# A change to a kernel

A Trainium2 kernel in Tile. Each change is traced through the code before it is run; then its result is given, and at the end why.

## The inputs

From the reference program:

~~~python
D_MODEL = 1024
BATCH = 1
SEQ = 256
DEPTH = 2
DEC_BATCH = 1
DEC_SEQ = 256
PAST_LEN = 128
GRID_W = 64
HEAD_DIM = 64
A_HEADS = D_MODEL // 256
A_V_DIM = 2 * HEAD_DIM
A_WIDTH = A_HEADS * A_V_DIM
B_HEADS = D_MODEL // 128
B_WIDTH = B_HEADS * HEAD_DIM
AB_IN = 3 * A_WIDTH + 3 * B_WIDTH
C_HEADS = D_MODEL // HEAD_DIM
C_KV_HEADS = C_HEADS // 4
C_GROUP = C_HEADS // C_KV_HEADS
C_IN = (C_HEADS + 2 * C_KV_HEADS) * HEAD_DIM
ROPE_AXIS_DIM = HEAD_DIM // 2
ROPE_THETA = 10000.0
NA_ROWS_MAX = 8
NA_COLS = 16
Q_BLOCK = 128
D_FF = 2816
NORM_EPS = 1e-6
N_EVEN = (DEPTH + 1) // 2
N_ODD = DEPTH // 2
kernel_name = 'hybrid_diff_na_axial_gqa_macaron_encoder'
_drawn_inputs = setup_inputs
def setup_inputs(seed: int = 0) -> dict:
    key = jax.random.key(seed)
    keys = jax.random.split(key, 32)
    def nrm(i, shape, scale):
        return scale * jax.random.normal(keys[i], shape, jnp.float32)
    def gain(i, shape):
        return 1.0 + 0.02 * jax.random.normal(keys[i], shape, jnp.float32)
    return {
        'x_prompt': nrm(0, (BATCH, SEQ, D_MODEL), 1.0),
        'x_sample': nrm(1, (DEC_BATCH, DEC_SEQ, D_MODEL), 1.0),
        'ffn1_norm': gain(2, (DEPTH, D_MODEL)),
        'ffn1_w_gate': nrm(3, (DEPTH, D_MODEL, D_FF), D_MODEL ** -0.5),
        'ffn1_w_up': nrm(4, (DEPTH, D_MODEL, D_FF), D_MODEL ** -0.5),
        'ffn1_w_down': nrm(5, (DEPTH, D_FF, D_MODEL), D_FF ** -0.5),
        'mix_norm': gain(6, (DEPTH, D_MODEL)),
        'ab_w_in': nrm(7, (N_EVEN, D_MODEL, AB_IN), D_MODEL ** -0.5),
        'ab_w_out': nrm(8, (N_EVEN, A_WIDTH + B_WIDTH, D_MODEL), (A_WIDTH + B_WIDTH) ** -0.5),
        'a_q_norm': gain(9, (N_EVEN, HEAD_DIM)),
        'a_k_norm': gain(10, (N_EVEN, HEAD_DIM)),
        'a_lambda_q1': nrm(11, (N_EVEN, HEAD_DIM), 0.1),
        'a_lambda_k1': nrm(12, (N_EVEN, HEAD_DIM), 0.1),
        'a_lambda_q2': nrm(13, (N_EVEN, HEAD_DIM), 0.1),
        'a_lambda_k2': nrm(14, (N_EVEN, HEAD_DIM), 0.1),
        'a_sub_norm': gain(15, (N_EVEN, A_V_DIM)),
        'b_q_norm': gain(16, (N_EVEN, HEAD_DIM)),
        'b_k_norm': gain(17, (N_EVEN, HEAD_DIM)),
        'b_rpb': nrm(18, (N_EVEN, B_HEADS, 2 * NA_ROWS_MAX - 1, 2 * NA_COLS - 1), 0.1),
        'c_w_in': nrm(19, (N_ODD, D_MODEL, C_IN), D_MODEL ** -0.5),
        'c_w_out': nrm(20, (N_ODD, C_HEADS * HEAD_DIM, D_MODEL), (C_HEADS * HEAD_DIM) ** -0.5),
        'c_q_norm': gain(21, (N_ODD, HEAD_DIM)),
        'c_k_norm': gain(22, (N_ODD, HEAD_DIM)),
        'ffn2_norm': gain(23, (DEPTH, D_MODEL)),
        'ffn2_w_gate': nrm(24, (DEPTH, D_MODEL, D_FF), D_MODEL ** -0.5),
        'ffn2_w_up': nrm(25, (DEPTH, D_MODEL, D_FF), D_MODEL ** -0.5),
        'ffn2_w_down': nrm(26, (DEPTH, D_FF, D_MODEL), D_FF ** -0.5),
        'final_norm': gain(27, (DEPTH, D_MODEL)),
    }
def setup_inputs(seed=0):
    import zlib
    import numpy as np
    out = dict(_drawn_inputs(seed))
    spreads = {}
    factors = {'ffn1_norm': 3.925,
     'mix_norm': 2.742,
     'a_q_norm': 4.968,
     'a_k_norm': 4.824,
     'a_lambda_k2': 2.714,
     'a_sub_norm': 5.149,
     'b_q_norm': 8.0,
     'b_k_norm': 8.0,
     'b_rpb': 4.661,
     'c_q_norm': 8.0,
     'c_k_norm': 8.0,
     'ffn2_norm': 5.307}
    for name, (base, spread) in spreads.items():
        noise = np.random.default_rng([zlib.crc32(name.encode()), seed]).standard_normal(out[name].shape)
        drawn = base * np.exp(spread * noise) if base else spread * noise
        out[name] = __import__('jax').numpy.asarray(drawn.astype(out[name].dtype))
    for name, factor in factors.items():
        out[name] = (out[name] * factor).astype(out[name].dtype)
    return out
~~~

## The kernel

This version passes the check below. Parts that the changes do not touch are left out, as marked.

~~~python
import math
from contextlib import ExitStack
import concourse.bass as bass
import concourse.tile as tile
from concourse import mybir
from concourse._compat import with_exitstack
F32 = mybir.dt.float32
F32R = mybir.dt.float32r
AF = mybir.ActivationFunctionType
ALU = mybir.AluOpType
AX = mybir.AxisListType
PSUM = bass.MemoryType.PSUM
P = 128
D = 1024
KC = D // P
T = 512
DFF = 2816
NFC = DFF // P
NH = 2
HF = NFC // NH
EPS = 1e-6
LAMBDA_INIT = 0.8 - 0.6 * math.exp(-0.3 * 0)
STAGES = 6
CST = {}
_n = 0
for _name, _w in (("ident", P), ("gain", 64), ("asub", 1), ("qk", 4), ("lam", 256),
                  ("cq", 64), ("cqs", 64), ("ck", 64), ("cks", 64), ("cos", 128), ("sin", 128)):
    CST[_name] = (_n, _w)
    _n += _w
NCST = _n
NPER = CST["lam"][0]
SIGNAL = 0.13
SLACK = 2.0
BANKS = {"acc": 3, "sc": 2, "tr": 2, "pv": 1}
class Clock:
    def __init__(self):
        self.t = {"pe": 0.0, "act": 0.0, "dve": 0.0, "pool": 0.0}
        self.at = {}
        self.used = {}
        self.rings = {}
    def spans(self, ap):
        pitch = max(ap.ap[0][0], 1)
        lo = ap.offset % pitch
        hi = lo + sum(st * (n - 1) for st, n in ap.ap[1:])
        name = ap.tensor.name
        return [(name, b) for b in range(lo // 128, hi // 128 + 1)]
    def ready(self, *waits):
        t = 0.0
        for w in waits:
            if isinstance(w, tuple):
                key, n = w
                last = self.rings.get(key, [])[-BANKS[key]:]
                last = last[:max(0, n - (BANKS[key] - len(last)))]
                t = max([t] + [self.used.get(name, 0.0) for name in last])
            else:
                t = max([t] + [self.at.get(k, (0.0, None))[0] for k in self.spans(w)])
        return t
    def alloc(self, t, key, bufs):
        ring = self.rings.setdefault(key, [])
        name = t.tensor.name
        if len(ring) >= bufs:
            self.at[name, "slot"] = (self.used.get(ring[-bufs], 0.0), None)
        ring.append(name)
        return t
    def issue(self, eng, cost, outs, ins):
        start = self.t[eng]
        for ap in outs + ins:
            for k in self.spans(ap) + [(ap.tensor.name, "slot")]:
                t, by = self.at.get(k, (0.0, None))
                start = max(start, t if by != eng else 0.0)
        end = start + cost
        self.t[eng] = end
        for ap in outs:
            for k in self.spans(ap):
                self.at[k] = (end + SIGNAL, eng)
        for ap in outs + ins:
            n = ap.tensor.name
            self.used[n] = max(self.used.get(n, 0.0), end + SIGNAL)
class Engine:
    def __init__(self, clock, name, eng):
        self.clock = clock
        self.name = name
        self.eng = eng
    def cost(self, op, out, ins, kw):
        psum = any(a.space == PSUM for a in ins)
        n = 1
        for d in out.shape[1:]:
            n *= d
        if self.name == "pe":
            if op == "transpose":
                return 0.109
            k = 4 if kw["rhs"].dtype == F32 else 1
            return k * max(n, 64) / (2390 if out.shape[0] > 64 else 4500)
        if self.name == "act":
            return (0.05 if psum else 0.093) + n / 1200 + 0.09 * sum(hasattr(v, "tensor") for k, v in kw.items() if k != "in_")
        if self.name == "pool":
            return 0.3 + 0.17 * n if n <= 16 else 0.1 + n / 450
        if op == "tensor_scalar":
            return 0.07 + 0.06 * (len(ins) > 1) + n / (960 if psum else 1920)
        return 0.07 + 0.06 * (op == "scalar_tensor_tensor") + n / 960
    def __getattr__(self, op):
        f = getattr(self.eng, op)
        def call(*args, **kw):
            outs = [args[0]] + ([kw["accum_out"]] if "accum_out" in kw else [])
            ins = [a for a in args[1:] if hasattr(a, "tensor")]
            ins += [a for k, a in kw.items() if hasattr(a, "tensor") and k != "accum_out"]
            size = ins[0] if op == "tensor_reduce" else args[0]
            self.clock.issue(self.name, self.cost(op, size, ins, kw), outs, ins)
            return f(*args, **kw)
        return call
class WeightStream:
    def __init__(self, nc, A, V, G, clock, raw_pool, pool, pieces):
        self.nc = nc
        self.A = A
        self.V = V
        self.G = G
        self.clock = clock
        self.raw_pool = raw_pool
        self.pool = pool
        self.pieces = pieces
        self.raw = {}
        self.ready = {}
        self.n_dma = 0
        self.n_split = 0
        self.n_use = 0
        self.col = 0
    def load_to(self, i):
        while self.n_dma <= min(i, len(self.pieces) - 1):
            src = self.pieces[self.n_dma]
            n = src.shape[1]
            t = self.raw_pool.tile([P, 2048], F32, tag="raw", name=f"raw{self.n_dma}")
            self.nc.sync.dma_start(t[:, :n], src)
            self.raw[self.n_dma] = (t, n)
            self.n_dma += 1
    def load_parts(self, n):
        src = self.pieces[0].rearrange("p (g k f) -> p g k f", g=2, k=n)
        t = self.raw_pool.tile([P, 2048], F32, tag="raw", name="raw0")
        self.raw[0] = (t, 2048)
        self.n_dma = 1
        for i in range(n):
            self.nc.sync.dma_start(t.rearrange("p (g k f) -> p g k f", g=2, k=n)[:, :, i], src[:, :, i])
            yield
    def split_part(self, n, i):
        t, _ = self.raw[0]
        if i == 0:
            hi = self.clock.alloc(self.pool.tile([P, 2048], F32R, tag="wh", name="wh0"), "wh", 3)
            lo = self.clock.alloc(self.pool.tile([P, 2048], F32R, tag="wl", name="wl0"), "wl", 3)
            self.ready[0] = (hi, lo)
            self.n_split = 1
        t, hi, lo = [a.rearrange("p (g k f) -> p g k f", g=2, k=n)[:, :, i] for a in (t, *self.ready[0])]
        self.A.activation(hi, t, AF.Copy)
        self.V.tensor_tensor(lo, t, hi.bitcast(F32), ALU.subtract)
    def split_some(self, i, cols):
        if self.n_split > min(i, len(self.pieces) - 1):
            return False
        k = self.n_split
        self.load_to(k)
        t, n = self.raw[k]
        if self.col == 0:
            hi = self.clock.alloc(self.pool.tile([P, 2048], F32R, tag="wh", name=f"wh{k}"), "wh", 3)
            lo = self.clock.alloc(self.pool.tile([P, 2048], F32R, tag="wl", name=f"wl{k}"), "wl", 3)
            self.ready[k] = (hi, lo)
        hi, lo = self.ready[k]
        c = slice(self.col, min(self.col + cols, n))
        self.A.activation(hi[:, c], t[:, c], AF.Copy)
        eng = self.V
        if cols == 512 and self.clock.t["pool"] <= max(self.clock.t["dve"], self.clock.t["act"]):
            eng = self.G
        eng.tensor_tensor(lo[:, c], t[:, c], hi[:, c].bitcast(F32), ALU.subtract)
        self.col += cols
        if self.col >= n:
            self.col = 0
            self.n_split += 1
            del self.raw[k]
        return True
    def pump(self, i, slices):
        parts = 0
        if self.n_split <= self.n_use:
            parts = -(-(2048 - self.col) // 512)
        if parts >= slices - 2 or max(self.clock.t["act"], self.clock.t["dve"]) <= self.clock.t["pe"]:
            self.split_some(i, 512)
    def split_to(self, i):
        while self.split_some(i, 2048):
            pass
    def next(self, ahead=2):
        i = self.n_use
        self.n_use += 1
        self.split_to(i + ahead)
        self.load_to(i + 4)
        return self.ready.pop(i)
@with_exitstack
def hybrid_trunk_kernel(ctx, tc, x, cst, wgu1, wd1, wgu2, wd2, win_ab, wout_ab, win_c, wout_c, ali, nab, y):
    nc = tc.nc
    clock = Clock()
    V = Engine(clock, "dve", nc.vector)
    A = Engine(clock, "act", nc.scalar)
    G = Engine(clock, "pool", nc.gpsimd)
    PE = Engine(clock, "pe", nc.tensor)
    per = ctx.enter_context(tc.tile_pool(name="per", bufs=1))
    rawp = ctx.enter_context(tc.tile_pool(name="rawp", bufs=2))
    wp = ctx.enter_context(tc.tile_pool(name="wp", bufs=3))
    sm = ctx.enter_context(tc.tile_pool(name="sm", bufs=4))
    acc_p = ctx.enter_context(tc.tile_pool(name="acc_p", bufs=BANKS["acc"], space=PSUM))
    sc_p = ctx.enter_context(tc.tile_pool(name="sc_p", bufs=BANKS["sc"], space=PSUM))
    tr_p = ctx.enter_context(tc.tile_pool(name="tr_p", bufs=BANKS["tr"], space=PSUM))
    pv_p = ctx.enter_context(tc.tile_pool(name="pv_p", bufs=BANKS["pv"], space=PSUM))
    ctx.enter_context(tc.manual_schedule())
    def acc(name):
        return clock.alloc(acc_p.tile([P, T], F32, tag="acc", name=name), "acc", BANKS["acc"])
    def trp(name):
        return clock.alloc(tr_p.tile([P, T], F32, tag="tr", name=name), "tr", BANKS["tr"])
    def scp(name):
        return clock.alloc(sc_p.tile([P, T], F32, tag="sc", name=name), "sc", BANKS["sc"])
    def pvp(name):
        return clock.alloc(pv_p.tile([P, T], F32, tag="pv", name=name), "pv", BANKS["pv"])
    def small(w, name):
        return sm.tile([P, 8], F32, tag=name, name=name)[:, :w]
    pieces = []
    for l in range(2):
        for h in range(NH):
            pieces += [wgu1[l, h * HF + f] for f in range(HF)]
            pieces += [wd1[l, h, d] for d in range(KC)]
        if l == 0:
            pieces += [win_ab[i] for i in range(12)] + [wout_ab[i] for i in range(4)]
        else:
            pieces += [win_c[i] for i in range(6)] + [wout_c[i] for i in range(4)]
        for h in range(NH):
            pieces += [wgu2[l, h * HF + f] for f in range(HF)]
            pieces += [wd2[l, h, d] for d in range(KC)]
    ws = WeightStream(nc, A, V, G, clock, rawp, wp, pieces)
    cs = per.tile([P, NPER], F32, name="cs")
    nc.sync.dma_start(cs, cst[:, :NPER])
    X = per.tile([P, KC, T], F32, name="X")
# ... lines 234 to 239 left out
    def C(name, a=0, b=None):
        o, w = CST[name]
        return cs[:, o + a:o + (w if b is None else b)]
    ident = C("ident")
    def gain(norm, l, c):
        j = (norm * 2 + l) * KC + c
        return C("gain", j, j + 1)
    ones = per.tile([P, P], F32, name="ones")
    V.memset(ones, 1.0)
    mhalf = per.tile([P, 16], F32, name="mhalf")
# ... lines 250 to 254 left out
    def pow_rsqrt(out, var):
        G.tensor_tensor(out, var, mhalf[:, :out.shape[1]], ALU.pow)
    class Norm:
        def __init__(self, gains, finals=None):
            self.gains = gains
            self.finals = finals
        def feed(self, c):
            self.feed_split(c)
            self.feed_squares(c, V)
        def feed_split(self, c):
            if c == 0:
                self.hi = per.tile([P, KC, T], F32R, tag="xh", name="xh")
                self.lo = per.tile([P, KC, T], F32R, tag="xl", name="xl")
                self.sums = [per.tile([P, T], F32, tag=f"sum{i}", name=f"sum{i}")
                             for i in range(1 if self.finals is None else 2)]
            g = self.gains[c]
            A.activation(self.hi[:, c], X[:, c], AF.Identity, scale=g)
            V.scalar_tensor_tensor(self.lo[:, c], in0=X[:, c], scalar=g, in1=self.hi[:, c].bitcast(F32),
                                   op0=ALU.mult, op1=ALU.subtract)
        def feed_squares(self, c, adder, tag="sq"):
            for i, s in enumerate(self.sums):
                sc = 1.0 if i == 0 else self.finals[c]
                if c == 0:
                    A.activation(s, X[:, c], AF.Square, scale=sc)
                else:
                    q = per.tile([P, T], F32, tag=tag, name="sq")
                    A.activation(q, X[:, c], AF.Square, scale=sc)
                    adder.tensor_tensor(s, s, q, ALU.add)
        def stats(self):
# ... lines 284 to 291 left out
            self.r = per.tile([P, 4], F32, tag="r", name="r")
            pow_rsqrt(self.r, m)
            self.s = self.r
            if n == 2:
# ... lines 296 to 303 left out
                self.s = per.tile([P, 4], F32, tag="s", name="s")
                V.tensor_tensor(self.s, q2, self.r, ALU.mult)
        def spread(self, r, pool, tag):
            return self.spread_done(self.spread_start(r), pool, tag)
        def spread_start(self, r):
            dg = per.tile([P, 4, P], F32, tag="sq", name="dg")
            V.tensor_tensor(dg, ident.unsqueeze(1).to_broadcast([P, 4, P]),
                            r.unsqueeze(2).to_broadcast([P, 4, P]), ALU.mult)
            return dg
        def spread_done(self, dg, pool, tag):
            ps = pvp("bc")
            PE.matmul(ps, lhsT=ones, rhs=dg.rearrange("p a b -> p (a b)"), start=True, stop=True)
            out = pool.tile([P, T], F32, tag=tag, name=tag, bufs=1)
            V.tensor_copy(out, ps)
            return out
    def product(ps, terms, first=True, last=True):
        n = len(terms)
        for i, (wh, wl, xh, xl) in enumerate(terms):
            PE.matmul(ps, lhsT=wh, rhs=xh, start=(first and i == 0), stop=False)
            PE.matmul(ps, lhsT=wh, rhs=xl, start=False, stop=False)
            PE.matmul(ps, lhsT=wl, rhs=xh, start=False, stop=(last and i == n - 1))
    def product_t(ps, terms, first=True, last=True):
        n = len(terms)
        for i, (xh, xl, wh, wl) in enumerate(terms):
            PE.matmul(ps, lhsT=xh, rhs=wh, start=(first and i == 0), stop=False)
            PE.matmul(ps, lhsT=xh, rhs=wl, start=False, stop=False)
            PE.matmul(ps, lhsT=xl, rhs=wh, start=False, stop=(last and i == n - 1))
    def ffn(norm, nxt, boundary=None, start=False):
        with tc.tile_pool(name="ffn", bufs=2, reuse_waits="tile") as fp:
            S = None
            for h in range(NH):
                acts = []
                held = []
                for f in range(HF):
# ... lines 338 to 346 left out
                    for g, k in order:
# ... lines 348 to 358 left out
                        if spread:
                            S = norm.spread_done(dg, fp, "S")
# ... lines 361 to 363 left out
                        gs = fp.tile([P, T], F32, tag="gs", name="gs")
                        V.tensor_tensor(gs, gate, S, ALU.mult)
                        sg = fp.tile([P, T], F32, tag="sg", name="sg")
                        A.activation(sg, gs, AF.Silu)
                        us = fp.tile([P, T], F32, tag="us", name="us")
                        V.tensor_tensor(us, up, S, ALU.mult)
                        a32 = fp.tile([P, T], F32, tag="a32", name="a32")
                        V.tensor_tensor(a32, sg, us, ALU.mult)
                        ah = fp.tile([P, T], F32R, tag="ah", name="ah", bufs=HF + 3)
                        al = fp.tile([P, T], F32R, tag="al", name="al", bufs=HF + 3)
# ... lines 374 to 380 left out
                    if boundary is not None and h == 0:
                        if f == 0:
                            dg = norm.spread_start(norm.r)
                        if f == 1:
                            R = norm.spread_done(dg, fp, "R")
# ... lines 386 to 402 left out
    class Last:
        def __init__(self, gains):
            self.gains = gains
            self.s = per.tile([P, T], F32, tag="sum0", name="lsum")
        def feed(self, d):
            if d == 0:
                A.activation(self.s, X[:, d], AF.Square)
            else:
                q = per.tile([P, T], F32, tag="sq", name="sq")
                A.activation(q, X[:, d], AF.Square)
                V.tensor_tensor(self.s, self.s, q, ALU.add)
            A.activation(X[:, d], X[:, d], AF.Identity, scale=self.gains[d])
        def part(self, d, cols):
            q = per.tile([P, T], F32, tag="sq", name="sq")[:, cols]
            A.activation(q, X[:, d, cols], AF.Square)
            V.tensor_tensor(self.s[:, cols], self.s[:, cols], q, ALU.add)
            A.activation(X[:, d, cols], X[:, d, cols], AF.Identity, scale=self.gains[d])
        def mean(self, cols):
            n = (cols.stop - cols.start) // P
            ps = scp("stat")
            for j in range(n):
                PE.matmul(ps[:, j:j + 1], lhsT=self.s[:, cols.start + j * P:cols.start + (j + 1) * P],
                          rhs=ones[:, 0:1], start=True, stop=True)
            m = small(n, "m")
            V.tensor_scalar(m, ps[:, :n], 1.0 / D, EPS, op0=ALU.mult, op1=ALU.add)
            self.r = small(n, "r2")
            pow_rsqrt(self.r, m)
        def spread_start(self, cols):
            n = (cols.stop - cols.start) // P
            self.dg = self.pool.tile([P, 4, P], F32, tag="gs", name="dg")[:, :n]
            V.tensor_tensor(self.dg, ident.unsqueeze(1).to_broadcast([P, n, P]),
                            self.r.unsqueeze(2).to_broadcast([P, n, P]), ALU.mult)
        def spread(self, cols):
            n = cols.stop - cols.start
            self.R = trp("bc")[:, :n]
            PE.matmul(self.R, lhsT=ones, rhs=self.dg.rearrange("p a b -> p (a b)"), start=True, stop=True)
        def put(self, cols, c0, c1):
            n = cols.stop - cols.start
            V.tensor_tensor(X[:, c0:c1, cols], X[:, c0:c1, cols],
                            self.R.unsqueeze(1).to_broadcast([P, c1 - c0, n]), ALU.mult)
            nc.sync.dma_start(y[c0:c1, :, cols].rearrange("c p t -> p c t"), X[:, c0:c1, cols])
    def down_last(acts, last):
        def weights():
            w = ws.next()
            return [a[:, :HF * P].rearrange("p (f d) -> p f d", f=HF) for a in w]
        def term(w, f, cols):
            return [(w[0][:, f], w[1][:, f], acts[f][0][:, cols], acts[f][1][:, cols])]
        def add(d, ps, cols):
            V.scalar_tensor_tensor(X[:, d, cols], in0=ps, scalar=0.5, in1=X[:, d, cols], op0=ALU.mult, op1=ALU.add)
        every = slice(0, T)
        for d in range(KC - 2):
            w = weights()
            ps = acc("dn")
            for f in range(HF):
                product(ps, term(w, f, every), f == 0, f == HF - 1)
            add(d, ps, every)
            last.feed(d)
        w = [weights(), weights()]
        a, b = slice(0, 256), slice(256, T)
        after = {
            (b, 0, 3): [(last.mean, a), (last.spread_start, a)],
            (b, 0, HF - 1): [(last.spread, a)] + [(last.put, a, c, c + 2) for c in range(0, KC, 2)],
            (b, 1, HF - 1): [(last.mean, b), (last.spread_start, b), (last.spread, b)]
                            + [(last.put, b, c, c + 2) for c in range(0, KC, 2)],
        }
        for cols in (a, b):
            for j in range(2):
                ps = acc("dn")[:, :cols.stop - cols.start]
                for f in range(HF):
                    product(ps, term(w[j], f, cols), f == 0, f == HF - 1)
                    if f == HF - 1:
                        add(KC - 2 + j, ps, cols)
                        last.part(KC - 2 + j, cols)
                    for do, *args in after.get((cols, j, f), []):
                        do(*args)
    class Interleave:
        def __init__(self, **buffers):
            self.free = buffers
            self.tasks = []
        def take(self, *names):
            for n in names:
                self.free[n] -= 1
                assert self.free[n] >= 0, n
        def give(self, *names):
            for n in names:
                self.free[n] += 1
        def add(self, gen):
            t = [gen, None, None, None]
            self.tasks.append(t)
            self.run(t)
        def run(self, t):
            r = next(t[0], None)
            if r is None:
                self.tasks.remove(t)
            else:
                t[1:] = r
        def can(self, t):
            return all(self.free[n] > 0 for n in t[2])
        def step(self, force=False):
            for t in sorted([t for t in self.tasks if not t[3]], key=lambda t: t[3] is None):
                busy = clock.t["dve"] - clock.t["pe"]
                if self.can(t) and clock.ready(*t[1]) <= clock.t["pe"] + max(busy, 0) + 0.3:
                    if t[3] is False or busy <= SLACK:
                        self.run(t)
            able = [t for t in self.tasks if self.can(t)]
            for t in able:
                if t[3] and clock.ready(*t[1]) <= clock.t["pe"] + 0.1:
                    self.run(t)
                    return True
            if force:
                assert able, "no task can run"
                self.run(min(able, key=lambda t: clock.ready(*t[1])))
                return True
            return False
        def steps(self):
            while self.step():
                pass
        def need(self, name):
            while self.free[name] <= 0:
                self.step(True)
    def in_proj_group(norm, w, req, stats, il):
        wh, wl = w
        wh = wh.rearrange("p (k n) -> p k n", k=KC)
        wl = wl.rearrange("p (k n) -> p k n", k=KC)
        il.need("acc")
        ps = acc("ip")
        for j in range(2):
            t = 2 * req + j
            cols = slice(t * P, (t + 1) * P)
            for k in range(KC):
                product_t(ps[:, j * 256:(j + 1) * 256], [(norm.hi[:, k, cols], norm.lo[:, k, cols], wh[:, k], wl[:, k])],
                          k == 0, k == KC - 1)
                if k % 4 == 3:
                    ws.pump(ws.n_use + 1, 8 - (4 * req + 2 * j + k // 4))
                    if not (j == 1 and k == KC - 1):
                        il.steps()
        if stats:
            norm.stats()
        return ps
    def out_proj(merged, nxt, il, korder):
        class Out:
            def __init__(self, d, w):
                self.d = d
                self.w = [a.rearrange("p (d k n) -> p d k n", d=2, k=KC) for a in w]
                self.ps = None
                self.left = list(korder)
            def bank(self):
                if not il.tasks:
                    return True
                return il.free["acc"] > 0 and clock.ready(("acc", 1)) <= clock.t["pe"]
            def some(self, n):
                done = 0
                while done < n and self.left and merged.ready(self.left[0]) and (self.ps is not None or self.bank()):
                    k = self.left.pop(0)
                    if self.ps is None:
                        il.need("acc")
                        il.take("acc")
                        self.ps = acc("op")
                    wh, wl = self.w
                    j = self.d % 2
                    product(self.ps, [(wh[:, j, k], wl[:, j, k], merged.hi[:, k], merged.lo[:, k])],
                            k == korder[0], not self.left)
                    done += 1
                if done and not self.left:
                    il.give("acc")
                    V.tensor_tensor(X[:, self.d], self.ps, X[:, self.d], ALU.add)
                    nxt.feed(self.d)
                return done
        w0 = ws.next(0)
        w1 = ws.next(0)
        outs = [Out(0, w0), Out(1, w0), Out(2, w1)]
        while il.tasks:
            ws.pump(ws.n_use, 100)
            if not il.step():
                for o in outs:
                    if o.some(2):
                        break
                else:
                    il.step(True)
        ws.split_to(ws.n_use)
        for i, o in enumerate(outs):
            o.some(KC)
            if i == 1:
                ws.split_to(ws.n_use + 1)
        Out(3, w1).some(KC)
        for dp in range(2, 4):
            w = ws.next()
            for j in range(2):
                Out(2 * dp + j, w).some(KC)
    def put_split(h, l, ps, scale=None):
        if scale is None:
            A.activation(h, ps, AF.Copy)
            V.tensor_tensor(l, ps, h.bitcast(F32), ALU.subtract)
        else:
            A.activation(h, ps, AF.Identity, scale=scale)
            V.scalar_tensor_tensor(l, in0=ps, scalar=scale, in1=h.bitcast(F32), op0=ALU.mult, op1=ALU.subtract)
    class Merged:
        def __init__(self, pool, il):
            self.il = il
            self.hi = pool.tile([P, KC, T], F32R, name="mh", bufs=1)
            self.lo = pool.tile([P, KC, T], F32R, name="ml", bufs=1)
            self.have = set()
        def ready(self, c):
            if not {(c, 0), (c, 1)} <= self.have:
                return False
            return not self.il.tasks or clock.ready(self.lo[:, c]) <= clock.t["pe"] + 0.1
        def put(self, c, req, ps, scale=None):
            cols = slice(req * 256, (req + 1) * 256)
            self.have.add((c, req))
            put_split(self.hi[:, c, cols], self.lo[:, c, cols], ps, scale)
    def scores(il, q, k, pool, bias, scale=None):
        sc = [scp("sc") for _ in range(2)]
        for qt in range(2):
            for j in range(2):
                qh, ql = [a[64 * j:64 * j + 64, qt * P:(qt + 1) * P] for a in q]
                kh, kl = [a[64 * j:64 * j + 64, :] for a in k]
                product(sc[j][:, qt * 256:(qt + 1) * 256], [(qh, ql, kh, kl)])
        il.take("e")
        e = pool.tile([P, 2, 2, 256], F32, tag="e", name="e")
        nm = small(4, "nm")
        sums = small(4, "sums")
        for j in range(2):
            if bias is None:
                V.tensor_reduce(nm[:, 2 * j:2 * j + 2], sc[j].rearrange("p (a k) -> p a k", a=2), AX.X,
                                ALU.max, negate=True)
                V.tensor_tensor(nm[:, 2 * j:2 * j + 2], nm[:, 2 * j:2 * j + 2], scale[:, j], ALU.mult)
            for qt in range(2):
                i = 2 * j + qt
                s = sc[j][:, qt * 256:(qt + 1) * 256]
                if bias is None:
                    A.activation(e[:, j, qt], s, AF.Exp, bias=nm[:, i:i + 1], scale=scale[:, j, qt:qt + 1],
                                 accum_out=sums[:, i:i + 1])
                else:
                    V.tensor_tensor_reduce(e[:, j, qt], s, bias(j, qt), -1.0, 3.0e38, op0=ALU.add, op1=ALU.min,
                                           accum_out=nm[:, i:i + 1])
                    A.activation(e[:, j, qt], e[:, j, qt], AF.Exp, bias=nm[:, i:i + 1], scale=-1.0,
                                 accum_out=sums[:, i:i + 1])
        return e, sums
    def inverse(sums):
        rec = small(4, "rec")
        V.reciprocal(rec, sums)
        return rec
    def evacuate(out, ps):
        if clock.t["act"] <= clock.t["dve"]:
            A.activation(out, ps, AF.Copy)
        else:
            V.tensor_copy(out, ps)
    def transpose_probs(p, pool):
        tp = trp("pt")
        for kt in range(2):
            for qt in range(2):
                PE.transpose(tp[:, kt * 256 + qt * P:kt * 256 + (qt + 1) * P], p[:, qt, kt * P:(kt + 1) * P], ident)
        return tp
    def pair_unit(il, e, sums, pool, pt_bufs, values, put, needs=()):
        yield [sums], [], False
        rec = inverse(sums)
        for j in range(2):
            for qt in range(2):
                i = 2 * j + qt
                V.tensor_scalar(e[:, j, qt], e[:, j, qt], rec[:, i:i + 1], None, op0=ALU.mult)
        yield [e, ("tr", 2)], ["PT2"], True
        pts = []
        il.take("PT2")
        for j in range(2):
            tp = transpose_probs(e[:, j], pool)
            pt = pool.tile([P, 2, 256], F32, tag="PT", name="PT", bufs=pt_bufs)
            evacuate(pt.rearrange("p a b -> p (a b)"), tp)
            pts.append(pt)
        il.give("e")
        yield pts + [("pv", 1)], ["pv", *needs], True
        pv = pvp("pv")
        for kt in range(2):
            for j in range(2):
                PE.matmul(pv[64 * j:64 * j + 64, :256], lhsT=values(kt, j), rhs=pts[j][:, kt], start=(kt == 0),
                          stop=(kt == 1), skip_group_check=True)
        il.give("PT2")
        put(pv[:, :256])
    def head_norms(norm, ps, req):
        sq = per.tile([P, T], F32, tag="sq", name="hsq")
        for j in range(2):
            t = 2 * req + j
            cols = slice(j * 256, (j + 1) * 256)
            A.activation(sq[:, cols], ps[:, cols], AF.Square, scale=norm.r[:, t:t + 1])
        yield [sq], [], None
        ss = small(8, "ss")
        V.tensor_reduce(ss, sq.rearrange("p (a d) -> p a d", d=64), AX.X, ALU.add)
        ms = small(8, "ms")
        V.tensor_scalar(ms, ss, 1.0 / 64, EPS, op0=ALU.mult, op1=ALU.add)
        rs = small(8, "rs")
        pow_rsqrt(rs, ms)
        return rs
    def scaled(norm, rs, req):
        out = small(8, "rt")
        V.tensor_tensor(out.rearrange("p (t a) -> p t a", t=2), rs.rearrange("p (t a) -> p t a", t=2),
                        norm.r[:, 2 * req:2 * req + 2].unsqueeze(2).to_broadcast([P, 2, 4]), ALU.mult)
        return out
    def mixer_ab(norm, nxt):
        with tc.tile_pool(name="ab", bufs=2, reuse_waits="tile") as ap:
            il = Interleave(acc=3, T=2, qkT=2, e=2, PT=8, PT2=4, o=2, pv=1, va0=0, va1=0)
            merged = Merged(ap, il)
            V_ = {}
            tabs = {}
            lamc = per.tile([P, T], F32, tag="sq", name="lamc")[:, :256]
            nc.sync.dma_start(lamc, cst[:, NPER:NPER + 256])
            lamp = ap.tile([P, 2, 64], F32, tag="o", name="lamp", bufs=2)
            lamv = lamc.rearrange("p (a b d) -> p a b d", a=2, b=2)
            V.tensor_tensor(lamp, lamv[:, :, 0], lamv[:, :, 1], ALU.mult)
            lams = ap.tile([P, 2], F32, name="lams", bufs=1)
            V.tensor_reduce(lams, lamp, AX.X, ALU.add)
            lame = ap.tile([P, 2], F32, name="lame", bufs=1)
            A.activation(lame, lams, AF.Exp)
            coef = ap.tile([P, 4], F32, name="coef", bufs=1)
            V.memset(coef, 1.0)
            nl = ap.tile([P, 1], F32, name="nl", bufs=1)
            V.tensor_tensor(nl, lame[:, 1:2], lame[:, 0:1], ALU.subtract)
            for i in (2, 3):
                V.tensor_scalar(coef[:, i:i + 1], nl, 1.0, -LAMBDA_INIT, op0=ALU.mult, op1=ALU.add)
            asub = ap.tile([P, 1], F32, name="asub", bufs=1)
            V.tensor_scalar(asub, C("asub"), 1.0 - LAMBDA_INIT, None, op0=ALU.mult)
            qk = ap.tile([P, 4], F32, name="qkg", bufs=1)
            V.tensor_copy(qk, C("qk"))
            for i in (0, 2):
                V.tensor_scalar(qk[:, i:i + 1], C("qk", i, i + 1), 0.125, None, op0=ALU.mult)
            def load_tab(key, src):
                t = ap.tile([P, 2, 256], F32, tag="tab", name="tab", bufs=4)
                nc.sync.dma_start(t, src)
                tabs[key] = t
            def v_group(ps, req, half, name):
                if name not in V_:
                    V_[name] = ap.tile([P, 4, 512], F32, tag="V", name=name, bufs=1)
                for j in range(2):
                    t = 2 * req + j
                    A.activation(V_[name][:, t, half * 256:(half + 1) * 256], ps[:, j * 256:(j + 1) * 256],
                                 AF.Identity, scale=norm.r[:, t:t + 1])
            def qk_prepare(ps, req, gq, unit):
                il.take("acc")
                rs = yield from head_norms(norm, ps, req)
                yield [rs], ["T"], None
                il.take("T")
                il.give("acc")
                rs = scaled(norm, rs, req)
                tt = ap.tile([P, 512], F32, tag="T", name="T")
                V.tensor_tensor(tt.rearrange("p (a d) -> p a d", d=64), ps.rearrange("p (a d) -> p a d", d=64),
                                rs.unsqueeze(2).to_broadcast([P, 8, 64]), ALU.mult)
                yield [tt, ("tr", 1)], ["qkT"], True
                il.take("qkT")
                tp = trp("qkt")
                for j in range(2):
                    for b in range(2):
                        PE.transpose(tp[:, b * 256 + j * P:b * 256 + (j + 1) * P],
                                     tt[:, j * 256 + b * P:j * 256 + (b + 1) * P], ident)
                qkh = ap.tile([P, 2, 256], F32R, tag="qkh", name="qkh", bufs=2)
                qkl = ap.tile([P, 2, 256], F32R, tag="qkl", name="qkl", bufs=2)
                for b in range(2):
                    put_split(qkh[:, b], qkl[:, b], tp[:, b * 256:(b + 1) * 256], qk[:, gq + b:gq + b + 1])
                il.give("T")
                yield [qkl, ("sc", 2)], ["e"], True
                yield from unit((qkh[:, 0], qkl[:, 0]), (qkh[:, 1], qkl[:, 1]), req)
            def na_unit(hp):
                def run(q, k, req):
                    e, sums = scores(il, q, k, ap, lambda j, qt: tabs["n", 2 * hp + j][:, qt])
                    il.give("qkT")
                    yield from pair_unit(
                        il, e, sums, ap, 8,
                        lambda kt, j: V_["vb"][:, 2 * req + kt, (2 * hp + j) * 64:(2 * hp + j + 1) * 64],
                        lambda ps: merged.put(4 + hp, req, ps))
                return run
            def diff_unit(h):
                def run(q, k, req):
                    e, sums = scores(il, q, k, ap, lambda j, qt: tabs["d", h][:, qt])
                    il.give("qkT")
                    yield [sums], [], False
                    cf = small(4, "cf")
                    V.tensor_tensor(cf, inverse(sums), coef, ALU.mult)
                    for qt in range(2):
                        V.tensor_scalar(e[:, 1, qt], e[:, 1, qt], cf[:, 2 + qt:3 + qt], None, op0=ALU.mult)
                        V.scalar_tensor_tensor(e[:, 0, qt], in0=e[:, 0, qt], scalar=cf[:, qt:qt + 1],
                                               in1=e[:, 1, qt], op0=ALU.mult, op1=ALU.add)
                    yield [e, ("tr", 1)], ["PT"], True
                    il.take("PT")
                    tp = transpose_probs(e[:, 0], ap)
                    pt = ap.tile([P, 2, 256], F32, tag="PT", name="PT", bufs=8)
                    evacuate(pt.rearrange("p a b -> p (a b)"), tp)
                    il.give("e")
                    yield [pt, ("pv", 1)], ["o", "pv", f"va{req}"], True
                    il.take("o", "pv")
                    pv = pvp("pv")
                    for qt in range(2):
                        for kt in range(2):
                            PE.matmul(pv[:, qt * P:(qt + 1) * P], lhsT=pt[:, kt, qt * P:(qt + 1) * P],
                                      rhs=V_["va"][:, 2 * req + kt, h * P:(h + 1) * P],
                                      start=(kt == 0), stop=(kt == 1))
                    il.give("PT")
                    ss = small(2, "oss")
                    o = ap.tile([P, 2, P], F32, tag="o", name="o", bufs=2)
                    for qt in range(2):
                        A.activation(o[:, qt], pv[:, qt * P:(qt + 1) * P], AF.Square, accum_out=ss[:, qt:qt + 1])
                    ms = small(2, "oms")
                    V.tensor_scalar(ms, ss, 1.0 / P, EPS, op0=ALU.mult, op1=ALU.add)
                    rs = small(2, "ors")
                    pow_rsqrt(rs, ms)
                    yield [rs], [], False
                    for qt in range(2):
                        V.tensor_scalar(o[:, qt], pv[:, qt * P:(qt + 1) * P], rs[:, qt:qt + 1], None, op0=ALU.mult)
                    il.give("pv")
                    yield [o, ("tr", 1)], [], True
                    tp = trp("ot")
                    for qt in range(2):
                        PE.transpose(tp[:, qt * P:(qt + 1) * P], o[:, qt], ident)
                    il.give("o")
                    merged.put(h, req, tp[:, :256], asub)
                return run
            for i in range(12):
                if i == 0:
                    load_tab(("n", 0), nab[0])
                    load_tab(("n", 1), nab[1])
                if 2 <= i < 5:
                    load_tab(("n", 2 * (i - 1)), nab[2 * (i - 1)])
                    load_tab(("n", 2 * (i - 1) + 1), nab[2 * (i - 1) + 1])
                if 5 <= i < 9:
                    load_tab(("d", i - 5), ali[i - 5])
                w = ws.next(0)
                for req in range(2):
                    ps = in_proj_group(norm, w, req, i == 0 and req == 0, il)
                    if i < 2:
                        v_group(ps, req, i, "vb")
                    elif i < 10:
                        unit, g = (na_unit(i - 2), 2) if i < 6 else (diff_unit(i - 6), 0)
                        il.add(qk_prepare(ps, req, g, unit))
                    else:
                        v_group(ps, req, i - 10, "va")
                        if i == 11:
                            il.give(f"va{req}")
                    il.steps()
            out_proj(merged, nxt, il, [4, 5, 6, 7, 0, 1, 2, 3])
    def mixer_c(norm, nxt):
        with tc.tile_pool(name="cc", bufs=2, reuse_waits="tile") as ap:
            il = Interleave(acc=3, T=2, qT=2, e=2, PT2=2, pv=1, k0=0, k1=0, v0=0, v1=0)
            merged = Merged(ap, il)
            vt = ap.tile([P, 4, 256], F32, name="cv", bufs=1)
            kTh = ap.tile([P, 4, T], F32R, name="kTh", bufs=1)
            kTl = ap.tile([P, 4, T], F32R, name="kTl", bufs=1)
            rope = {}
            o0, o1 = CST["cq"][0], NCST
            ropec = ap.tile([P, o1 - o0], F32, name="ropec", bufs=1)
            nc.sync.dma_start(ropec, cst[:, o0:o1])
            def RC(name):
                o, w = CST[name]
                return ropec[:, o - o0:o - o0 + w]
            for nm in ("cq", "ck"):
                rc = ap.tile([P, 2, 64], F32, name=nm + "c", bufs=1)
                rsn = ap.tile([P, 2, 64], F32, name=nm + "s", bufs=1)
                cosv = RC("cos").rearrange("p (t d) -> p t d", t=2)
                sinv = RC("sin").rearrange("p (t d) -> p t d", t=2)
                V.tensor_tensor(rc, cosv, RC(nm).unsqueeze(1).to_broadcast([P, 2, 64]), ALU.mult)
                V.tensor_tensor(rsn, sinv, RC(nm + "s").unsqueeze(1).to_broadcast([P, 2, 64]), ALU.mult)
                rope[nm] = (rc, rsn)
            def roped(ps, req, nm, buffer):
                il.take("acc")
                rs = yield from head_norms(norm, ps, req)
# ... lines 863 to 866 left out
                a = ap.tile([P, 512], F32, tag="ra", name="ra")
                b = ap.tile([P, 512], F32, tag="rb", name="rb", bufs=1)
# ... lines 869 to 875 left out
                il.give("acc")
                (G if clock.t["pool"] <= clock.t["dve"] else V).tensor_tensor(a, a, b, ALU.add)
                yield [rs], [], None
                return a, scaled(norm, rs, req)
            def k_prepare(ps, req):
                a, rs = yield from roped(ps, req, "ck", "e")
                kd = ap.tile([P, 2, 4, 2, 64], F32, tag="e", name="kd")
# ... lines 883 to 897 left out
            def q_prepare(ps, req, kv):
                a, rs = yield from roped(ps, req, "cq", "T")
                yield [a, ("tr", 1)], ["qT"], True
                il.take("qT")
                tp = trp("qt")
                for b in range(2):
                    for j in range(2):
                        PE.transpose(tp[:, b * 256 + j * P:b * 256 + (j + 1) * P],
                                     a[:, j * 256 + b * P:j * 256 + (b + 1) * P], ident)
                qTh = ap.tile([P, 2, 256], F32R, tag="qTh", name="qTh", bufs=2)
                qTl = ap.tile([P, 2, 256], F32R, tag="qTl", name="qTl", bufs=2)
# ... lines 909 to 914 left out
            def unit(q, b, req, kv, rs):
                e, sums = scores(il, q, [a[:, kv, req * 256:(req + 1) * 256] for a in (kTh, kTl)], ap, None,
                                 rs.rearrange("p (q b j) -> p b j q", q=2, b=2)[:, b])
                if b == 1:
                    il.give("qT")
                yield from pair_unit(il, e, sums, ap, 4,
                                     lambda kt, j: vt[:, 2 * req + kt, kv * 64:(kv + 1) * 64],
                                     lambda ps: merged.put(2 * kv + b, req, ps), [f"v{req}"])
            for i in range(6):
                w = ws.next(0)
                for req in range(2):
# ... lines 926 to 928 left out
                    elif i == 2:
                        for j in range(2):
                            t = 2 * req + j
                            A.activation(vt[:, t], ps[:, j * 256:(j + 1) * 256], AF.Identity,
                                         scale=norm.r[:, t:t + 1])
                        il.give(f"v{req}")
                    else:
# ... lines 936 to 938 left out
    def gains(norm, l):
        return [gain(norm, l, c) for c in range(KC)]
    comb = per.tile([P, KC], F32, name="comb")
# ... lines 942 to 976 left out
def kernel(**inputs):
# ... lines 978 to 984 left out
    def gate_up(g, u):
        w = np.stack([g, u], 1).reshape(2, 2, KC, P, NFC, P)
        return con(w.transpose(0, 4, 3, 1, 2, 5)).reshape(2, NFC, P, 2 * KC * P)
    def down(w):
        w = w.reshape(2, NH, HF, P, KC, P)
        return con(w.transpose(0, 1, 4, 3, 2, 5)).reshape(2, NH, KC, P, HF * P)
    def in_proj(w, cols):
        w = w[:, cols].reshape(KC, P, -1, 256)
        return con(w.transpose(2, 1, 0, 3)).reshape(-1, P, KC * 256)
    def out_proj(w):
        w = w.reshape(KC, P, 4, 2, P)
        return con(w.transpose(2, 1, 3, 0, 4)).reshape(4, P, 2 * KC * P)
# ... lines 997 to 1021 left out
    cos = np.tile(np.cos(ang).astype(f32).reshape(256, 1, 32), (1, 2, 1)).reshape(256, 64)
    sn = np.sin(ang).astype(f32).reshape(256, 32)
    sin = np.concatenate([-sn, sn], 1)
    def tok(t):
        return con(t.reshape(2, P, 64).transpose(1, 0, 2)).reshape(P, 128)
    def rows(v):
        return np.broadcast_to(v[None, :], (P, v.shape[0]))
# ... lines 1029 to 1031 left out
    parts = {
# ... lines 1033 to 1035 left out
        "qk": np.stack([np.tile(a[k][0], 2) for k in ("a_q_norm", "a_k_norm", "b_q_norm", "b_k_norm")], 1),
# ... lines 1037 to 1050 left out
    args = [nc.dram_tensor(k, v.shape, F32, kind="ExternalInput").ap() for k, v in arrays.items()]
    args.append(nc.dram_tensor("y", (KC, P, T), F32, kind="ExternalOutput").ap())
# ... lines 1053 to 1058 left out
~~~

## The check

Each version is built for the chip and then run in the instruction-level simulator with its race detector on. The run must end, and the outputs must be finite and agree with the reference within bounds. A version can fail by a data race, a semaphore race, a deadlock, NaN or inf, wrong values, a read of memory that it has not written, or a refusal by the build. The simulator fills memory that was never written with NaN and refuses most reads of bytes that still belong to an earlier tile. Tile gives a tile its slot at its first write; tiles of one tag take their slots in the order in which the code first writes them, while other ready work may be reordered; a deadlock over slots is found when the kernel is built.

## Change 1, to the kernel above

~~~diff
--- before.py
+++ after.py
@@ -30,7 +30,7 @@
 NCST = _n
 NPER = CST["lam"][0]
 SIGNAL = 0.13
-SLACK = 2.0
+SLACK = 0.3
 BANKS = {"acc": 3, "sc": 2, "tr": 2, "pv": 1}
 class Clock:
     def __init__(self):
@@ -647,6 +647,11 @@
             A.activation(out, ps, AF.Copy)
         else:
             V.tensor_copy(out, ps)
+    def times(out, x, scale):
+        if clock.t["act"] + 0.4 < clock.t["dve"] + 0.27:
+            A.activation(out, x, AF.Identity, scale=scale)
+        else:
+            V.tensor_scalar(out, x, scale, None, op0=ALU.mult)
     def transpose_probs(p, pool):
         tp = trp("pt")
         for kt in range(2):
@@ -659,7 +664,7 @@
         for j in range(2):
             for qt in range(2):
                 i = 2 * j + qt
-                V.tensor_scalar(e[:, j, qt], e[:, j, qt], rec[:, i:i + 1], None, op0=ALU.mult)
+                times(e[:, j, qt], e[:, j, qt], rec[:, i:i + 1])
         yield [e, ("tr", 2)], ["PT2"], True
         pts = []
         il.take("PT2")
~~~

### Trace

1. The diff, hunk by hunk.
   - `SLACK = 2.0` becomes `SLACK = 0.3`; it is read only in `Interleave.step`, in `if t[3] is False or busy <= SLACK`.
   - A new closure `times(out, x, scale)` issues either `A.activation(... AF.Identity, scale=scale)` or `V.tensor_scalar`. It touches no tag or pool.
   - In `pair_unit`, the four in-place scalings of `e[:, j, qt]` by `rec[:, i:i + 1]` go through `times`. Buffers: tag "e" (F32, [P,2,2,256]) and the small tile "rec" ([P,8], `bufs=4`).

2. Operands of the new activation. `e[:, j, qt]` is [128,256] fp32 in SBUF, input equal to output. `rec[:, i:i + 1]` is a [128,1] fp32 operand, one value per partition. The Trainium skill's ScalarE page says ACTIVATE computes func(scale*in+bias), with scale an immediate or a per-partition pointer. `feed_split` already has the form `A.activation(self.hi[:, c], X[:, c], AF.Identity, scale=g)`. In-place use appears in `Last.feed`, on `X[:, d]`. The operands are legal, and the value is e*rec in fp32, equal to the multiply apart from rounding.

3. Model clock. `Engine.call` takes `outs=[args[0]]`, and `ins` from `args[1:]` and keywords with a `tensor` attribute: here x and scale. `AF.Identity` is positional; `args[1:]` is filtered by `hasattr(a, "tensor")`, so the enum drops out. `cost` for act iterates `kw.items()` and finds scale: 0.093 + 256/1200 + 0.09, about 0.396, matching 0.4. `V.tensor_scalar` gives 0.13 + 256/1920, about 0.263. `times` is defined in the kernel body beside `evacuate`, so the names A, V and clock resolve.

4. Does anything order the engine change? First pass, j=0, qt=0: e is written by `A.activation(..., AF.Exp, ... accum_out=sums)`. `inverse(sums)` on VectorE writes `rec`, then the multiply may run on ScalarE. The write of rec precedes the read in program order, and Tile derives cross-engine waits from tile accesses. Last pass, i=3, reads `rec[:, 3:4]`; rec has four columns. The following `PE.transpose(... p[:, qt, ...])` reads e after either engine's write. Mixed choices among the four write disjoint 256-column slices. No unordered pair shows.

5. Does ScalarE reading `rec` prolong its slot into a deadlock? "rec" has four slots, and its readers are issued in the same uninterrupted stretch between two yields, so a fifth rec waits only for instructions already issued earlier. Per-engine order agrees with code order: manual scheduling is entered by `tc.manual_schedule()`. Every wait therefore points backwards. No cycle arises here.

6. Does the lower SLACK reorder tasks badly? In `step`, `t[3] is False` tasks run regardless; `None` tasks need `busy <= 0.3`. The skipped `None` tasks are those of `head_norms` (`yield [sq], [], None`) and qk_prepare (`["T"]`, None). Can one starve? With `force`, `able` holds every task whose `can` is true, whatever t[3]; if no t[3] True task in it is ready for PE, `step` runs the earliest ready one. `need("acc")` forces steps until acc is given back; a waiting None task with empty names is able.

7. Could `able` be empty with tasks delayed? Take mixer_ab: T=2, qkT=2, e=2, PT2=4. T holders wait for qkT; qkT holders for e; e holders wait for PT2, PT or nothing. PT2 holders wait for pv, given after o's chain whose later stages need nothing. diff at "va0" holds PT, not e. PT has 8 credits against eight diff units (4 heads by 2 requests), so all can park there. Slots for tag "PT" are 8; na units use two tiles each under a PT2 credit.

8. Do PT tiles of parked diff units collide with na tiles over the slots? Suppose a late na unit allocates after parked diff tiles. Eight slots: a ninth tile takes one that has been freed, and waits only if all eight are held. Suppose diff tiles park from i=6 on, while na units linger; na tiles are then allocated between diff tiles, and all eight slots could be held by tiles whose pv matmul is issued only later. PE would need the na transposes' `evacuate` first, a cycle. How long can na linger? Requests of i=2..5 enter before i=6, and each new group requires `need("acc")`, with 3 credits; qkT and e are two each, so at most a few linger. Parked diffs total at most 8 only after i=9, and slots "sc" and "e" force na units through ahead. For the cycle, a ninth PT allocation must follow a parked diff tile; na tasks come earlier in `self.tasks`, and `step` runs the first able ready task in that order. An na unit holding e blocks at most one of two e credits, and a unit needs about one group per stage, so filling all eight slots this way is remote.

9. Are small tiles overtaken? `rs` is written in head_norms and read in `scaled` after `yield [rs], ["T"], None`; "rs" has four slots. The tasks between hold an acc credit, three at most, so three rs live and the ring of four holds. In roped, the `rt` result is held while waiting for "qT" and through both units; q_prepare and roped are partly left out, so their count is not settled by the printed lines. `sums` lives across `yield [sums], [], False`; holders have e, at most two. "oss" and "ors" live under pv, one.

10. Is the shared "sq" tag overtaken? `head_norms` yields between writing `sq` and its `V.tensor_reduce`, under a None task which the smaller SLACK may delay. Tag "sq" sits in `per` with `bufs=1`. A second group's `hsq` is first written on ScalarE by `A.activation`, which must wait for the earlier tile's release. If task 1 is still parked at `yield [sq]` when `il.add` starts task 2, the second Square waits for a reduce issued later on VectorE. Does the reduce wait for ScalarE's later work? It needs only the first sq and an "ss" slot, whose last reader is on VectorE; but VectorE's instructions issued between may wait on ScalarE work behind the blocked Square, such as `put_split`'s subtract. That is a cycle.

11. Can task 1 stay parked for a whole group? A group is 48 matmuls of 256 columns, each 256/2390 = 0.107, about 5.1 in model time per request, with `il.steps()` called after every four k but the last. At each of the calls `busy` must exceed 0.3, or the Square must not yet be ready in model time. `pump` adds VectorE or GpSimd subtracts of 0.6 only when that engine is behind PE, or when `parts` demands it. Under force, too, task 1 may be passed over for earlier-ready ones. With SLACK 2.0 a backlog of 2 was tolerated; at 0.3, VectorE running steadily ahead of 0.3 past PE parks `hsq`. A na score stage alone loads four reductions of about 0.34, and the diff unit adds more, while `t[3] is False` tasks run regardless and extend `busy`. True tasks require no dve limit at all. So VectorE backlog through one group of 5.1 is plausible: per request na unit VectorE work is about 0.6 tt, two subtracts 0.8, four 1.4, four scalings 1.05, evacuations and splits 1.2, plus weight subtract 1.1, near 6 against PE's roughly 5.1 plus attention matmuls of about 5. PE total near 10 exceeds this, so backlog mostly drains between.

12. Weighing. The moved scaling is legal and ordered, and it relieves VectorE, lowering `busy`. The riskiest new freedom is the delayed `hsq` reduction at one slot of "sq"; the averages in step 11 favour its draining before the next group. The forecast is a pass, with a deadlock found at build as the main alternative.

Verdict before the run: it passes the check (chance of passing: 69 in 100).

### Result

The version deadlocked.

~~~text
DeadlockException: Deadlock detected!
Tile raw138_10657 (needed by I-10658, InstDMACopy from kernel.py::132) is waiting for a slot of tag 'raw' of pool 'rawp' (bufs=2); all of that tag's slots are held by raw136_10164, raw137_10430.
Tile hsq_11034 (needed by I-11035, InstActivation from kernel.py::109) is waiting for a slot of tag 'sq' of pool 'per' (bufs=1); all of that tag's slots are held by hsq_10926.
If the tiles on a line above must be live at the same time, raise bufs= for their tag or give some of them another tag.
  line 1058, in kernel: with tile.TileContext(nc) as tc:
~~~

## Trying a fix

Step 10 found this fault. `hsq_11034` needs tag `sq` of pool `per` (bufs=1), held by `hsq_10926`, whose reduction `SLACK = 0.3` left parked. The `raw138_10657` line, blocked by `raw136_10164` and `raw137_10430`, follows from stalled splits. A one-holder credit must order reduction before next Square.

~~~diff
--- before.py
+++ after.py
@@ -488,4 +488,5 @@
                 self.free[n] += 1
         def add(self, gen):
+            self.need("sq")
             t = [gen, None, None, None]
             self.tasks.append(t)
@@ -683,5 +684,6 @@
         il.give("PT2")
         put(pv[:, :256])
-    def head_norms(norm, ps, req):
+    def head_norms(il, norm, ps, req):
+        il.take("sq")
         sq = per.tile([P, T], F32, tag="sq", name="hsq")
         for j in range(2):
@@ -692,4 +694,5 @@
         ss = small(8, "ss")
         V.tensor_reduce(ss, sq.rearrange("p (a d) -> p a d", d=64), AX.X, ALU.add)
+        il.give("sq")
         ms = small(8, "ms")
         V.tensor_scalar(ms, ss, 1.0 / 64, EPS, op0=ALU.mult, op1=ALU.add)
@@ -704,5 +707,5 @@
     def mixer_ab(norm, nxt):
         with tc.tile_pool(name="ab", bufs=2, reuse_waits="tile") as ap:
-            il = Interleave(acc=3, T=2, qkT=2, e=2, PT=8, PT2=4, o=2, pv=1, va0=0, va1=0)
+            il = Interleave(acc=3, T=2, qkT=2, e=2, PT=8, PT2=4, o=2, pv=1, va0=0, va1=0, sq=1)
             merged = Merged(ap, il)
             V_ = {}
@@ -742,5 +745,5 @@
             def qk_prepare(ps, req, gq, unit):
                 il.take("acc")
-                rs = yield from head_norms(norm, ps, req)
+                rs = yield from head_norms(il, norm, ps, req)
                 yield [rs], ["T"], None
                 il.take("T")
@@ -843,5 +846,5 @@
     def mixer_c(norm, nxt):
         with tc.tile_pool(name="cc", bufs=2, reuse_waits="tile") as ap:
-            il = Interleave(acc=3, T=2, qT=2, e=2, PT2=2, pv=1, k0=0, k1=0, v0=0, v1=0)
+            il = Interleave(acc=3, T=2, qT=2, e=2, PT2=2, pv=1, k0=0, k1=0, v0=0, v1=0, sq=1)
             merged = Merged(ap, il)
             vt = ap.tile([P, 4, 256], F32, name="cv", bufs=1)
@@ -865,5 +868,5 @@
             def roped(ps, req, nm, buffer):
                 il.take("acc")
-                rs = yield from head_norms(norm, ps, req)
+                rs = yield from head_norms(il, norm, ps, req)
                 while il.free[buffer] <= 0:
                     yield [], [buffer], None
~~~

`need("sq")` steps tasks until the parked `V.tensor_reduce` is issued, and that task waits on no credit, so it is always able. The next Square then waits only on earlier instructions, in both mixers. No memory is added. The forced steps may reorder tasks: up to three `acc` holders and two `T` holders could strain the four slots of "rs", or overtake "ra". Older tasks are normally ready first, so a pass is likelier. Chance of passing: 77 in 100.

The patched version was refused by the build.

~~~text
ValueError: generator already executing
  line 490, in add: self.need("sq")
  line 523, in need: self.step(True)
  line 511, in step: self.run(t)
  line 495, in run: r = next(t[0], None)
~~~

### A second try, on top of the first

The build stopped before the scheduler, so the run does not test the cause; the patch fell short in where it put `self.need("sq")`. The message shows `add` calling `need`, then `step`, `run` and `next(t[0], None)` on a generator that was still executing. `add` is therefore reached from inside a running task, likely in the left-out end of `q_prepare`, which would add the `unit` tasks. With the one credit taken by a later parked `head_norms`, `need` steps the tasks, and the task that made the call is still in `self.tasks`. The repair has to wait where no generator runs. The end of `in_proj_group` is such a place: both mixers call it in their plain loops, just before the new `head_norms` task is added. The credit's take and give stay.

~~~diff
--- before.py
+++ after.py
@@ -488,5 +488,4 @@
                 self.free[n] += 1
         def add(self, gen):
-            self.need("sq")
             t = [gen, None, None, None]
             self.tasks.append(t)
@@ -538,4 +537,5 @@
                     if not (j == 1 and k == KC - 1):
                         il.steps()
+        il.need("sq")
         if stats:
             norm.stats()
~~~

`need` now runs only outside generators, and `in_proj_group` returns with the "sq" credit free, so the next `head_norms` can take it and every earlier reduction is already issued. Nested `add` calls no longer step anything. The left-out lines of `mixer_c` likely add the task straight after the group. The remaining risk is forced reordering that overtakes "rs" or "ra" slots, a deadlock the build has not yet had the chance to show; a pass remains likelier. Chance of passing: 77 in 100.

The patched version passed the check.

The pass confirms that ordering each reduction before the next Square removes the deadlock, with `SLACK = 0.3` and `times` kept; no chip ran it. It cures the fault, though some postponement is lost. "just before the new `head_norms` task is added" is too wide: `v_group` passes of `mixer_ab` also reach `il.need("sq")` and add none. That `q_prepare` adds the `unit` tasks, and that `mixer_c` calls the group likewise, were guesses at left-out lines.

## Why change 1 failed

A tile read after a yield is safe when its read is issued before another task first writes the same one-slot tag. If the read is issued later, that write waits for it, and the build deadlocks once anything that the read stands behind waits for work behind the write. This follows from `bufs=1`, the code-order first writes that Tile keeps and the per-engine order that `tc.manual_schedule()` fixes. Before the change no credit enforced it in `head_norms`: the looser `SLACK = 2.0` merely let the reduction out early enough, a margin and not a guarantee.

On a chip. The build stops while the instructions are being ordered, so no program exists and nothing reaches a chip.

The trace in hindsight. Step 10 had the mechanism. Step 11 closed it on averages: "backlog mostly drains between". One pair of groups with `busy` above 0.3 at the unforced calls can be enough, and averages cannot exclude that.

Step 11 also counted only the `mixer_ab` path, and the stall is in `mixer_c`. By the order of `pieces`, numbers 130 to 135 are `win_c` and 136 to 139 are `wout_c`, so `load_to(i + 4)` first asks for `raw138` when `mixer_c` takes piece 134, and both `hsq` tiles carry later numbers than that load. Step 11 never weighed `mixer_c`, where `scores` with `bias is None` issues two `V.tensor_reduce` of 0.07 + 512/960, about 0.60 each.

Its "attention matmuls of about 5" is too high. An na unit's scores take 12 × 0.107 = 1.28, its eight probability transposes 0.87, its four q/k transposes 0.44 and its four pv matmuls 0.91, about 3.5 in all. Its VectorE sum near 6 leaves out the `head_norms` reduce, another 0.60. Its 0.6 for a `pump` subtract holds on VectorE only: on GpSimd the model charges 0.1 + 512/450, about 1.24. Nor does `pump` test "that engine": apart from the `parts` clause it asks that ScalarE and VectorE both be no further than PE, and it never tests GpSimd against PE.

Step 6 leaned on `force`, though `need("acc")` does not force while a credit is free. Its list of delayed None tasks left out `yield [rs], [], None` in `roped`. That yield comes after `il.give("acc")`, so step 9's "three rs live" does not follow from the acc credits in `mixer_c`. Step 12 repeated the average as its verdict.

To carry over. When a change tightens the threshold that releases a parked task, check every tile left live across its yield: if its tag has one slot and no credit counts it, test the worst backlog at each release point, not the average.
